# Transformer layer with convolution, linear attention, attention and mixture of experts

A Trainium2 kernel in Tile, and a series of changes to it. Each change is traced through the code, then its result is given.

The kernel runs one layer over 256 tokens of width 2048. Input projections stream weight halves through the five slots of tag `slot`, split weights and activations into high and low parts and multiply them on PE, while generators in `tasks` (gate, linear attention, convolution, attention) advance through `pump`. Routing then sorts the 32 experts into the ranks of `GROUPS`; `gather` builds token rows with selection matmuls, and `experts` loads gate, up and down weights by DMA, multiplies, and adds results back through `scatter`. At group 10 the weights reuse the last five tiles of `ring`, and a load is skipped by `cond` when its rank has no tokens. The framework derives waits from tile accesses, releases a tile after its last accessor, and leaves PE in written order inside `tc.manual_schedule`.

## The inputs

The reference program's inputs, by name, type and shape:

~~~text
x: float32 [1, 256, 2048]
p: float32 [1, 1, 256, 256]
w_in: float32 [1, 2048, 5648]
conf_dw_w: float32 [1, 31, 512]
conf_dw_b: float32 [1, 512]
conf_ln_g: float32 [1, 512]
conf_ln_b: float32 [1, 512]
gla_w_g2: float32 [1, 16, 256]
gla_b_g2: float32 [1, 256]
gla_norm_g: float32 [1, 128]
sc_conv_w: float32 [1, 3, 512]
mix_scale: float32 [1, 2048]
w_out: float32 [1, 2048, 2048]
rel_bias: float32 [32, 8]
ln1_g: float32 [1, 2048]
ln1_b: float32 [1, 2048]
router_g_w: float32 [1, 2048, 4]
router_g_b: float32 [1, 4]
router_e_w: float32 [1, 2048, 32]
router_e_b: float32 [1, 32]
exp_w_gate: float32 [1, 32, 2048, 256]
exp_w_up: float32 [1, 32, 2048, 256]
exp_w_down: float32 [1, 32, 256, 2048]
ple_w_gate: float32 [1, 2048, 2048]
ple_b_gate: float32 [1, 2048]
ple_w_proj: float32 [1, 256, 2048]
ln2_g: float32 [1, 2048]
ln2_b: float32 [1, 2048]
~~~

## The kernel

This version passes the check below. Parts that the changes do not touch are left out, as marked.

~~~python
import math
from contextlib import ExitStack
import numpy as np
import concourse.bass as bass
import concourse.tile as tile
from concourse import mybir
from concourse._compat import with_exitstack
F32 = mybir.dt.float32
F32R = mybir.dt.float32r
I32 = mybir.dt.int32
AF = mybir.ActivationFunctionType
ALU = mybir.AluOpType
AX = mybir.AxisListType
ET = mybir.EngineType
PSUM = bass.MemoryType.PSUM
DRAM = bass.MemoryType.DRAM
P = 128
T = 256
NT = T // P
D = 2048
KT = D // P
NE = 32
DE = 256
ALPHA = 2.0 ** 0.25
LN_EPS = 1e-5
RMS_EPS = 1e-6
NEG = -1.0e30
BLOCKS = dict(v=1536, qk=1024, r=2064, cg=512, ca=0, cq=2576, ck=3088, cv=3600, sc=4624, sh=5136, sb=4112)
CHUNK = 32
GROUPS = [range(8, 12), range(12, 16), range(16, 20), [2, 3], range(20, 24), [0],
          range(24, 28), [4, 5], [1], [6, 7], range(28, 32)]
EXTRA = [[0], [1], [2], [3, 4], [5, 6, 8, 9], range(10, 14), range(14, 18)]
class Columns:
    def __init__(self):
        self.parts, self.at, self.n = [], {}, 0
    def add(self, name, a):
        a = np.asarray(a, np.float32)
        full = np.zeros((P, a.shape[1]), np.float32)
        full[:a.shape[0]] = a
        self.parts.append(full)
        self.at[name] = (self.n, a.shape[1])
        self.n += a.shape[1]
    def array(self):
        return np.ascontiguousarray(np.concatenate(self.parts, axis=1))
def _shape_tables():
    i = np.arange(P)
# ... lines 47 to 49 left out
    lasting.add("io", np.tile(np.arange(256), (P, 1)))
    lasting.add("i32", np.tile(np.arange(32), (P, 1)))
    lasting.add("r32", np.tile(32 - np.arange(32), (P, 1)))
    lasting.add("r32p", 32 - i[:, None])
    lasting.add("sid", i[:, None] + P * np.arange(18)[None, :])
    base, cap, over = np.zeros(32), np.zeros(32), np.zeros(32)
    for g, ranks in enumerate(GROUPS):
        for q, r in enumerate(ranks):
            cap[r] = P // len(ranks)
            base[r] = g * P + q * cap[r]
    for g, ranks in enumerate(EXTRA):
        for q, r in enumerate(ranks):
            over[r] = (len(GROUPS) + g) * P + q * P // len(ranks)
    lasting.add("tab", np.tile(np.concatenate([base, cap, over - cap - base]), (P, 1)))
    early.add("gm", (i[:, None] <= i[None, :]) & (i[:, None] // CHUNK == i[None, :] // CHUNK))
# ... lines 65 to 72 left out
    early.add("lc", np.tile(np.where(mult > 0, np.log(np.maximum(mult, 1)), NEG), (8, 1)))
    return lasting, early
def _layout(inp):
    lasting, early = _shape_tables()
    by_k = lambda w: w.reshape(KT, P, -1).transpose(1, 0, 2).reshape(P, -1)
    vec = lambda a: np.asarray(a).reshape(-1, P).T
    gla = Columns()
    for name in ("conf_dw_w", "conf_dw_b", "conf_ln_g", "conf_ln_b", "mix_scale", "gla_b_g2", "gla_norm_g",
                 "sc_conv_w", "ln1_g", "ln1_b"):
        lasting.add(name, vec(inp[name]))
    lasting.add("g16", np.asarray(inp["ln1_g"]).reshape(P, KT))
    lasting.add("b16", np.asarray(inp["ln1_b"]).reshape(P, KT))
    lasting.add("rbias", np.tile(np.concatenate([inp["router_g_b"][0], inp["router_e_b"][0]]), (P, 1)))
    vecs = np.zeros((2, 32, 512), np.float32)
    vecs[:, :20] = np.concatenate([np.asarray(inp[n]).reshape(4, 512) for n in
                                   ("ple_b_gate", "ln1_g", "ln1_b", "ln2_g", "ln2_b")])
    lasting.add("wr", by_k(np.concatenate([inp["router_g_w"][0], inp["router_e_w"][0]], axis=1)))
    w_in = np.asarray(inp["w_in"])[0]
    gla.add("wgl", by_k(w_in[:, 2048:2064]))
    gla.add("wg2", inp["gla_w_g2"][0])
    gla.add("relb", inp["rel_bias"])
    tiles = lambda w: w.reshape(2, 8, P, 512).transpose(0, 2, 1, 3)
    by_cols = lambda w: np.stack([tiles(w[:, c:c + 512]) for c in range(0, D, 512)])
    return {
        "vecs": vecs.reshape(64, 512), "lasting": lasting.array(), "early": early.array(), "gla": gla.array(),
        "xT": np.asarray(inp["x"])[0].T.reshape(KT, P, T).transpose(1, 0, 2),
        "x": inp["x"], "pT": np.asarray(inp["p"])[0, 0].T.reshape(2, P, T).transpose(1, 0, 2),
        "w_in": np.stack([tiles(w_in[:, c:c + 512]) for c in BLOCKS.values()]),
        "w_out": by_cols(np.asarray(inp["w_out"])[0]), "ple_w_gate": by_cols(np.asarray(inp["ple_w_gate"])[0]),
        "exp_w_gu": np.concatenate([inp["exp_w_gate"][0], inp["exp_w_up"][0]], axis=2),
        "exp_w_down": np.asarray(inp["exp_w_down"])[0], "ple_w_proj": np.asarray(inp["ple_w_proj"])[0],
    }, (lasting.at, early.at, gla.at)
@with_exitstack
def trunk(ctx, tc, where, vecs_d, lasting, early, gla, xT, x, pT_d, w_in, w_out, ple_w_gate, exp_w_gu, exp_w_down, ple_w_proj, out):
    nc = tc.nc
    V, S, G, PE = nc.vector, nc.scalar, nc.gpsimd, nc.tensor
    x, out = x[0], out[0]
    at_l, at_e, at_g = where
    cp = ctx.enter_context(tc.tile_pool(name="c", bufs=1))
    bx = ctx.enter_context(tc.tile_pool(name="bx", bufs=2))
    bm = ctx.enter_context(tc.tile_pool(name="bm", bufs=2))
    sl = ctx.enter_context(tc.tile_pool(name="sl", bufs=5))
    wk = ctx.enter_context(tc.tile_pool(name="wk", bufs=8))
    sm = ctx.enter_context(tc.tile_pool(name="sm", bufs=1))
    dr = ctx.enter_context(tc.tile_pool(name="dr", bufs=1, space=DRAM))
    phase = ctx.enter_context(ExitStack())
    st = phase.enter_context(tc.tile_pool(name="st", bufs=8, reuse_waits="tile"))
    pp = phase.enter_context(tc.tile_pool(name="pp", bufs=4, space=PSUM, reuse_waits="tile"))
    def bank(name="bank", tag="mx", bufs=None):
        return pp.tile([P, 512], F32, name=name, tag=tag, bufs=bufs)
    def work(shape, dt=F32, name="w"):
        return wk.tile(shape, dt, name=name, tag="w")
    def stage(shape, dt=F32R, name="st"):
        return st.tile(shape, dt, name=name, tag="st")
    def slot(shape, name="slot"):
        return sl.tile(shape, F32, name=name, tag="slot")
    def f32(ap):
        return ap.bitcast(F32)
    n_wr = at_l["wr"][0]
    cl = cp.tile([P, n_wr], F32, name="cl")
    wr = cp.tile([P, KT, 36], F32, name="wr", tag="wr")
    ce = work([P, early.shape[1]], name="ce")
    cg_ = work([P, gla.shape[1]], name="cg_")
    def const(name, r=P, t=None):
        a, n = (at_l if t is None else t)[name]
        return {id(None): cl, id(at_e): ce, id(at_g): cg_}[id(t)][0:r, a:a + n]
    def col(name, i=0):
        a = at_l[name][0] + i
        return cl[:, a:a + 1]
    def dww(k, cb):
        return col("conf_dw_w", k * 4 + cb)
    ident, i32, r32 = const("ident"), const("i32"), const("r32")
    ones = cp.tile([P, P], F32, name="ones")
    V.memset(ones, 1.0)
    eps_ln = cp.tile([P, 2], F32, name="eps")
    V.memset(eps_ln[:, 0:1], LN_EPS)
    V.memset(eps_ln[:, 1:2], RMS_EPS)
    def small_loads():
        nc.sync.dma_start(cl, lasting[:, 0:n_wr])
        nc.sync.dma_start(cg_, gla)
        nc.sync.dma_start(ce, early)
        nc.sync.dma_start(wr, lasting[:, n_wr:n_wr + KT * 36].rearrange("p (k c) -> p k c", k=KT))
    xin = slot([P, KT, T], "xin")
    xh = bx.tile([P, KT, T], F32R, name="xh", tag="x")
    xl = bx.tile([P, KT, T], F32R, name="xl", tag="x")
    def load_x(q):
        ks = slice(4 * q, 4 * q + 4)
        nc.sync.dma_start(xin[:, ks], xT[:, ks])
        for j in range(2):
            ks = slice(4 * q + 2 * j, 4 * q + 2 * j + 2)
            S.copy(xh[:, ks], xin[:, ks])
            V.tensor_sub(xl[:, ks], xin[:, ks], f32(xh[:, ks]))
    mh = bm.tile([P, KT, T], F32R, name="mh", tag="m")
    ml = bm.tile([P, KT, T], F32R, name="ml", tag="m")
# ... lines 167 to 169 left out
    def pump(n=1):
        debt[0] = debt[0] + n if tasks else 0
        while debt[0] >= 1 and tasks:
            try:
                next(tasks[0])
                debt[0] -= 1
            except StopIteration:
                tasks.pop(0)
        if not tasks:
            debt[0] = 0
    def drain():
        while tasks:
            pump()
    def load_half(w, name, n=2, before=None):
        s = slot([P, 8, 512], name)
        m = 8 // n
        for q in range(n):
            if before is not None:
                before(q)
            nc.sync.dma_start(s[:, m * q:m * q + m], w[:, m * q:m * q + m])
        return s
    def split(w):
        wh = stage([P, 512], F32R, "wh")
        wl = stage([P, 512], F32R, "wl")
        S.copy(wh, w)
        e = G if nsplit[0] % 3 == 2 else V
        nsplit[0] += 1
        e.tensor_sub(wl, w, f32(wh))
        return wh, wl
    def proj_ch(name, rate=1):
        w = w_in[list(BLOCKS).index(name)]
        bs = [bank(name + "0", "ps"), bank(name + "1", "ps")]
        for k in range(KT):
            if k % 8 == 0:
                s = load_half(w[k // 8], name + "w")
            wh, wl = split(s[:, k % 8, :])
            for cb in range(4):
                o = bs[cb // 2][:, (cb % 2) * T:(cb % 2 + 1) * T]
                h, l = wh[:, cb * P:(cb + 1) * P], wl[:, cb * P:(cb + 1) * P]
                PE.matmul(o, h, xh[:, k, :], start=(k == 0 and cb % 2 == 0), stop=False, skip_group_check=True)
                PE.matmul(o, h, xl[:, k, :], start=False, stop=False, skip_group_check=True)
                PE.matmul(o, l, xh[:, k, :], start=False, stop=(k == KT - 1), skip_group_check=True)
            pump(rate)
        return [bs[cb // 2][:, (cb % 2) * T:(cb % 2 + 1) * T] for cb in range(4)]
    def proj_tok(w, name, lh, ll, rate=1, first=False, order=range(KT)):
        bs = [bank(name + "0", "ps"), bank(name + "1", "ps")]
        for i, k in enumerate(order):
            if i % 8 == 0:
                if first:
                    s = load_half(w[k // 8], name + "w", 4, (lambda q: q % 2 == 0 and load_x(k // 4 + q // 2)))
                    if k:
                        small_loads()
                else:
                    s = load_half(w[k // 8], name + "w")
            wh, wl = split(s[:, k % 8, :])
            for t in range(NT):
                ts = slice(t * P, (t + 1) * P)
                PE.matmul(bs[t], lh[:, k, ts], wh, start=i == 0, stop=False)
                PE.matmul(bs[t], ll[:, k, ts], wh, start=False, stop=False)
                PE.matmul(bs[t], lh[:, k, ts], wl, start=False, stop=i == KT - 1)
            pump(rate)
        return bs
    def put_mix(kt, y):
        n = y.shape[1]
        S.copy(mh[:, kt:kt + n, :], y)
        V.tensor_sub(ml[:, kt:kt + n, :], y, f32(mh[:, kt:kt + n, :]))
    vb = proj_tok(w_in[0], "v", xh, xl, first=True)
    vv = work([P, 2, 512], name="vv")
    for t in range(NT):
        S.copy(vv[:, t, :], vb[t])
    wgl = const("wgl", t=at_g).rearrange("p (k c) -> p k c", k=KT)
    glh = stage([P, KT, 16], name="glh")
    gll = stage([P, KT, 16], name="gll")
    S.copy(glh, wgl)
    V.tensor_sub(gll, wgl, f32(glh))
    b = bank("gl")
    for k in range(KT):
        PE.matmul(b[:16, :T], glh[:, k, :], xh[:, k, :], start=k == 0, stop=False)
        PE.matmul(b[:16, :T], glh[:, k, :], xl[:, k, :], start=False, stop=False)
        PE.matmul(b[:16, :T], gll[:, k, :], xh[:, k, :], start=False, stop=k == KT - 1)
    glT = work([16, T], name="glT")
    V.tensor_copy(glT, b[:16, :T])
    e12 = work([P, 2, 2, T], name="e12")
    e34 = work([P, 2, 2, T], name="e34")
    dec = cp.tile([P, 16], F32, name="dec")
    def v4(a):
        return a.rearrange("p b (n c) -> p (b n) c", c=32)
    def gla_gate():
        zb = bank("z")
        for blk in range(2):
            PE.matmul(zb[:, blk * T:(blk + 1) * T], const("wg2", 16, at_g)[:, blk * P:(blk + 1) * P], glT, start=True, stop=True)
        zz = work([P, 2, 2, T], name="zz")
        z, az = zz[:, 0], zz[:, 1]
        for blk in range(2):
            V.tensor_scalar(z[:, blk, :], zb[:, blk * T:(blk + 1) * T], col("gla_b_g2", blk), None, op0=ALU.add)
        yield
        S.activation(az, z, AF.Abs)
        S.activation(az, az, AF.Exp, scale=-1.0)
        yield
        S.activation(az, az, AF.Ln, bias=1.0)
        V.tensor_scalar_min(z, z, 0.0)
        V.tensor_sub(az, z, az)
        yield
        cm = work([P, T], name="cm")
        V.memset(cm, 1.0)
        V.memset(cm.rearrange("p (n c) -> p n c", c=32)[:, :, 0:1], 0.0)
        V.tensor_scalar_mul(az, az, 1.0 / 16)
        yield
        bb = z
        for blk in range(2):
            V.tensor_tensor_scan(bb[:, blk, :], cm, az[:, blk, :], 0.0, ALU.mult, ALU.add)
            yield
        b4 = v4(bb)
        dd = az
        V.tensor_sub(v4(dd), b4, b4[:, :, 16:17].to_broadcast([P, 16, 32]))
        S.activation(e12[:, 0], dd, AF.Exp)
        S.activation(e12[:, 1], dd, AF.Exp, scale=-1.0)
        yield
        V.tensor_sub(v4(e34[:, 1]), b4[:, :, 31:32].to_broadcast([P, 16, 32]), b4)
        S.activation(e34[:, 0], bb, AF.Exp)
        S.activation(e34[:, 1], e34[:, 1], AF.Exp)
        V.tensor_copy(dec[:, :, None], v4(e34[:, 0])[:, :, 31:32])
        yield
    tasks.append(gla_gate())
    us = proj_ch("qk")
    drain()
# ... lines 296 to 303 left out
    def gla_state():
# ... lines 305 to 308 left out
        for hh in range(2):
            o = 64 * hh
            b = bank("st")
            for t in range(NT):
                ts = slice(t * P, (t + 1) * P)
                for blk in range(2):
                    PE.matmul(b[:, (2 * t + blk) * P:(2 * t + blk + 1) * P], kk[o:o + 64, 0, blk, ts],
                              qq[o:o + 64, 0, blk, ts], start=True, stop=True, tile_position=(o, 0))
            s_ = work([P, 4, P], name="sT")
            V.tensor_mul(s_, b.rearrange("p (h i) -> p h i", h=4),
                         const("gm", t=at_e)[:, None, :].to_broadcast([P, 4, P]))
            sT.append(s_)
            yield
        for t in range(NT):
            b = bank("kdt")
            for blk in range(2):
                PE.transpose(b[:, blk * P:(blk + 1) * P], kk[:, 1, blk, t * P:(t + 1) * P], ident)
            S.copy(kd[:, t, :], b[:, 0:256])
        yield
        for t in range(NT):
# ... lines 329 to 334 left out
        for n in range(7):
# ... lines 336 to 344 left out
            for h in range(4):
# ... lines 346 to 348 left out
                if n == 0:
                    V.tensor_copy(cur[hs, blk, vs], u)
                else:
                    V.scalar_tensor_tensor(cur[hs, blk, vs], prv[hs, blk, vs],
                                           dec[hs, blk * 8 + n:blk * 8 + n + 1], u, op0=ALU.mult, op1=ALU.add)
            n1 = n + 1
            t1, c1 = n1 // 4, n1 % 4
            for blk in range(2):
                PE.matmul(ob[t1][32 * c1:32 * c1 + 32, blk * 256:(blk + 1) * 256],
                          qq[:, 1, blk, n1 * 32:(n1 + 1) * 32], cur[:, blk, :],
                          start=False, stop=True, skip_group_check=True, tile_position=(0, 32 * c1))
            yield
    tasks.append(gla_state())
    rb = proj_ch("r")
    drain()
    sr = work([P, 4, T], name="sr")
    cg = cp.tile([P, 4], F32, name="cg")
    V.tensor_scalar(cg, const("mix_scale")[:, 4:8], col("gla_norm_g"), None, op0=ALU.mult)
    for h in range(4):
        S.activation(sr[:, h, :], rb[h], AF.Silu)
    def gla_out():
# ... lines 370 to 372 left out
        for t in range(NT):
            o_ = work([P, 2, 4, P], name="o")
            V.tensor_copy(o_[:, 0], ob[t].rearrange("p (h v) -> p h v", h=4))
            ss = sm.tile([P, 3, 4], F32, name=f"ss{t}")
# ... lines 377 to 388 left out
        for kt in range(4):
            put_mix(4 + kt, yb[:, kt:kt + 1, :])
            yield
    tasks.append(gla_out())
    gate = proj_ch("cg")
    drain()
# ... lines 395 to 398 left out
    hp = work([P, 4, T], name="hp")
    for cb in range(4):
        V.tensor_mul(hp[:, cb, :], au[cb], sg[:, cb, :])
    def conv():
        ya = work([P, 4, T], name="ya")
        for cb in range(4):
            V.tensor_scalar(ya[:, cb, :], hp[:, cb, :], dww(30, cb), col("conf_dw_b", cb), op0=ALU.mult, op1=ALU.add)
            for d in range(1, 31):
                V.scalar_tensor_tensor(ya[:, cb, d:T], hp[:, cb, 0:T - d], dww(30 - d, cb), ya[:, cb, d:T],
                                       op0=ALU.mult, op1=ALU.add)
                if d % 3 == 0:
                    yield
        b = bank("mu")
        for cb in range(4):
            PE.matmul(b[:, 0:T], ones, ya[:, cb, :], start=cb == 0, stop=cb == 3)
        V.scalar_tensor_tensor(ya, b[:, None, 0:T].to_broadcast([P, 4, T]), -1.0 / 512, ya, op0=ALU.mult, op1=ALU.add)
        yield
        sq = work([P, 4, T], name="sq")
        S.activation(sq, ya, AF.Square)
        b = bank("var")
        for cb in range(4):
            PE.matmul(b[:, 0:T], ones, sq[:, cb, :], start=cb == 0, stop=cb == 3)
        yield
        rs = work([P, 2, T], name="rs")
        S.activation(rs[:, 0], b[:, 0:T], AF.Sqrt, scale=1.0 / 512, bias=eps_ln[:, 0:1])
        V.reciprocal(rs[:, 1], rs[:, 0])
        yield
        V.tensor_mul(ya, ya, rs[:, 1:2, :].to_broadcast([P, 4, T]))
        yield
        for cb in range(4):
            S.activation(ya[:, cb, :], ya[:, cb, :], AF.Silu, scale=col("conf_ln_g", cb), bias=col("conf_ln_b", cb))
            V.tensor_scalar_mul(ya[:, cb, :], ya[:, cb, :], col("mix_scale", cb))
            yield
        for cb in range(4):
            put_mix(cb, ya[:, cb:cb + 1, :])
            yield
    def bias_table():
        gb = bank()
        PE.matmul(gb[:8, :384], const("relb", 32, at_g), const("oh", 32, at_e), start=True, stop=True)
        gv_s = work([8, 384], name="gvec")
        V.tensor_add(gv_s, gb[:8, :384], const("lc", 8, at_e))
        gdram = dr.tile([8, 384], F32, name="gdram")
        G.dma_start(gdram, gv_s)
        trev = [work([P, 4, 256], name="trev") for _ in range(2)]
        g0 = gdram[:, :]
        for j in range(2):
            G.dma_start(trev[j], bass.AP(tensor=g0.tensor, offset=g0.offset + j * 4 * 384,
                                         ap=[[1, P], [384, 4], [1, 256]]))
        return trev
    tasks.append(conv())
    cq = proj_ch("cq")
    trev = bias_table()
    q_ = work([P, 4, T], name="q_")
    for cb in range(4):
        S.activation(q_[:, cb, :], cq[cb], AF.Copy, scale=0.125)
    ck = proj_ch("ck")
    k_ = work([P, 4, T], name="k_")
    for cb in range(4):
        S.copy(k_[:, cb, :], ck[cb])
    for j in range(4):
        b = bank("bt")
        tv = trev[j // 2][:, 2 * (j % 2):2 * (j % 2) + 2, :]
        PE.matmul(b, const("aj", t=at_e), tv, start=True, stop=True)
        S.copy(tv, b.rearrange("p (h j) -> p h j", h=2))
    cv = proj_tok(w_in[list(BLOCKS).index("cv")], "cv", xh, xl)
    v_ = work([P, 2, 512], name="v_")
    for t in range(NT):
        S.copy(v_[:, t, :], cv[t])
    def attention():
        for h in range(8):
            o, blk = 64 * (h % 2), h // 2
            b = bank("s")
            PE.matmul(b[:, 0:256], q_[o:o + 64, blk, P:T], k_[o:o + 64, blk, :], start=True, stop=True,
                      tile_position=(o, 0))
            PE.matmul(b[:, 256:384], q_[o:o + 64, blk, 0:P], k_[o:o + 64, blk, 0:P], start=True, stop=True,
                      tile_position=(o, 0))
            sc_ = work([P, 384], name="sc_")
            tb = trev[h // 4][:, h % 4, :]
            mm = sm.tile([P, 3, 2], F32, name="mm", bufs=3)
# ... lines 478 to 494 left out
            pt = work([P, 384], name="pt")
            S.copy(pt, b[:, 0:384])
            if h % 2 == 0:
                cb_ = bank("co")
            PE.matmul(cb_[o:o + 64, 0:T], v_[:, 0, h * 64:(h + 1) * 64], pt[:, 0:T], start=True, stop=False,
                      skip_group_check=True, tile_position=(0, o))
            PE.matmul(cb_[o:o + 64, P:T], v_[:, 1, h * 64:(h + 1) * 64], pt[:, T:384], start=False, stop=True,
                      skip_group_check=True, tile_position=(0, o))
            yield
            if h % 2 == 1:
# ... lines 505 to 507 left out
                yield
    tasks.append(attention())
    scb = proj_ch("sc")
    s1 = work([P, 4, T], name="s1")
    for cb in range(4):
        S.copy(s1[:, cb, :], scb[cb])
    shb = proj_ch("sh")
    hd = work([P, 4, T], name="hd")
# ... lines 516 to 518 left out
    def sconv():
        for cb in range(4):
            V.tensor_scalar_mul(cd[:, cb, :], hd[:, cb, :], col("sc_conv_w", 8 + cb))
            for d in (1, 2):
                V.scalar_tensor_tensor(cd[:, cb, d:T], hd[:, cb, 0:T - d], col("sc_conv_w", 4 * (2 - d) + cb), cd[:, cb, d:T],
                                       op0=ALU.mult, op1=ALU.add)
            V.tensor_scalar_mul(cd[:, cb, :], cd[:, cb, :], col("mix_scale", 12 + cb))
            yield
# ... lines 527 to 533 left out
    stat = cp.tile([P, NT, 4, 6], F32, name="stat")
    agg = cp.tile([P, 9, NT], F32, name="agg")
    pT = cp.tile([P, 2, T], F32, name="pT", tag="pT")
    def rows(tiles, t, db):
        return tiles[t][db // 2][:, (db % 2) * 512:(db % 2 + 1) * 512]
# ... lines 539 to 551 left out
    for db in range(4):
# ... lines 553 to 557 left out
        if db == 1:
            nc.sync.dma_start(pT, pT_d)
            vecs, pick = cp.tile([64, 512], F32R, name="vecs"), cp.tile([64, 20], F32R, name="pick")
# ... lines 561 to 570 left out
    st = ctx.enter_context(tc.tile_pool(name="st2", bufs=1, reuse_waits="tile"))
    pp = ctx.enter_context(tc.tile_pool(name="pp2", bufs=2, space=PSUM, reuse_waits="tile"))
    def stage(shape, dt=F32, name="st", tag="a", bufs=3):
        return st.tile(shape, dt, name=name, tag=tag, bufs=bufs)
    NPRE = 3
    half0 = bm.tile([P, 8, 512], F32, name="plw", tag="m")
# ... lines 577 to 584 left out
    def ple_load(n=1):
        for _ in range(min(n, len(small))):
            db, i = small.pop(0)
            w = work([P, 2, 512], name="plw")
            if i < 32:
                nc.sync.dma_start(w, ple_w_gate[db, (i // 4) % 2, :, 2 * (i % 4):2 * (i % 4) + 2])
            else:
                nc.sync.dma_start(w, ple_w_proj[:, db * 512:(db + 1) * 512].rearrange("(k p) c -> p k c", p=P))
            ple_w[i] = w
    def spread(o, row, start, stop):
        PE.matmul(o, pick[:, row:row + 1].to_broadcast([64, P]), vecs, start=start, stop=stop,
                  skip_group_check=True)
# ... lines 597 to 622 left out
    x1T = bm.tile([P, KT, T], F32, name="x1T", tag="m")
    x1h = bx.tile([P, NT, D], F32R, name="x1h", tag="x")
    x1l = bx.tile([P, NT, D], F32R, name="x1l", tag="x")
# ... lines 626 to 640 left out
    def route(k2):
        for k in (2 * k2, 2 * k2 + 1):
            o = 64 * (k % 2)
            PE.matmul(rl[o:o + 36, 0:T], wr[:, k, :], x1T[:, k, :], start=k < 2, stop=k >= KT - 2,
                      skip_group_check=True, tile_position=(0, o))
# ... lines 646 to 682 left out
    def rt(*shape):
        n = int(np.prod(shape))
        if used[0] + n > 512:
            used[0] = 0
            rts.append(stage([P, 512], F32, name="rt", tag="y", bufs=4))
        a = rts[-1][:, used[0]:used[0] + n]
        used[0] += n
        if len(shape) == 1:
            return a
        names = "abcd"[:len(shape)]
        return a.rearrange("p (" + " ".join(names) + ") -> p " + " ".join(names),
                           **{c: v for c, v in zip(names, shape)})
# ... lines 695 to 697 left out
    def first_max(v, n):
        m, q, m2 = rt(2, 1), rt(2, n), rt(2, 1)
        V.reduce_max(m, v, axis=AX.X)
        V.tensor_tensor(q, v, m.to_broadcast([P, 2, n]), op=ALU.is_equal)
        V.tensor_mul(q, q, r32[:, None, 0:n].to_broadcast([P, 2, n]))
        V.reduce_max(m2, q, axis=AX.X)
        V.tensor_tensor(q, q, m2.to_broadcast([P, 2, n]), op=ALU.is_equal)
        return m, q
# ... lines 706 to 714 left out
    E = rt(2, 2, 32)
# ... lines 716 to 718 left out
    A = rt(2, 32)
# ... lines 720 to 734 left out
    orders = sm.tile([1, 66], I32, name="orders")
# ... lines 736 to 755 left out
    sg4 = cp.tile([P, 4], F32, name="sg4")
# ... lines 757 to 765 left out
    def selection(g0, n):
        w = n * P
        rel = sm.tile([P, 4], F32, name="rel", bufs=2)
        V.tensor_scalar_add(rel, sg4, -128.0 * g0)
        m_ = stage([P, 2, w], F32R, name="M")
        m0 = stage([P, 2, w], F32, name="M0")
        io = const("io")[:, 0:w]
        for t in range(NT):
            V.tensor_scalar(m0[:, t, :], io, rel[:, t:t + 1], None, op0=ALU.is_equal)
            V.scalar_tensor_tensor(m_[:, t, :], io, rel[:, 2 + t:3 + t], m0[:, t, :], op0=ALU.is_equal, op1=ALU.add)
        return m_
    def gather(m_, n, xg, tags=(("mx", 2),)):
        w = n * P
        per = 512 // w
        for k0 in range(0, KT, per):
            b = bank("xg", *tags[k0 // per % len(tags)])
            for j in range(per):
                o = b[:, j * w:(j + 1) * w]
                i = 0
                for t in range(NT):
                    for xx in (x1h, x1l):
                        PE.matmul(o, xx[:, t, k0 + j::KT], m_[:, t, :], start=(j == 0 and i == 0),
                                  stop=i == 3, skip_group_check=True)
                        i += 1
            for j in range(per):
                k = k0 + j
                if j % 2:
                    S.activation(xg[:, k], b[:, j * w:(j + 1) * w], AF.Identity, scale=const("g16")[:, k:k + 1],
                                 bias=const("b16")[:, k:k + 1])
                else:
                    V.tensor_scalar(xg[:, k], b[:, j * w:(j + 1) * w], const("g16")[:, k:k + 1],
                                    const("b16")[:, k:k + 1], op0=ALU.mult, op1=ALU.add)
            yield
    def gathered(n):
        return bm.tile([P, KT, n * P], F32, name="xg", tag="m")
# ... lines 801 to 812 left out
    sB = cp.tile([P, 2, T], F32, name="sB", tag="sB")
    gB = cp.tile([P, 2, T], F32, name="gB", tag="wr")
    for src, dst in ((sg4, sB), (gt.rearrange("p c t o -> p (c t o)"), gB)):
        dg = stage([P, 4, P], F32, name="diag")
        V.tensor_mul(dg, ident[:, None, :].to_broadcast([P, 4, P]), src[:, :, None].to_broadcast([P, 4, P]))
        b = bank("bc")
        PE.matmul(b, ones, dg.rearrange("p a b -> p (a b)"), start=True, stop=True)
        S.copy(dst.rearrange("p c t -> p (c t)"), b)
    trans_.close()
    def start_sum():
        for db in range(4):
            for i in range(2):
                b = bank("g1")
                spread(b, 4 + 4 * i + db, True, True)
                for t in range(NT):
                    xv = rows(xs, t, db)
                    if i:
                        V.scalar_tensor_tensor(xv, b, ALPHA, xv, op0=ALU.mult, op1=ALU.add)
                    else:
                        V.scalar_tensor_tensor(xv, b, ALPHA, xv, op0=ALU.mult, op1=ALU.mult)
                yield
    gbB = []
    def second_norm_rows():
        for i in range(2):
            gbB.append([work([P, 1024], name="gbB") for _ in range(2)])
            for db in range(4):
                b = bank("bg")
                spread(b, 12 + 4 * i + db, True, True)
                S.copy(gbB[i][db // 2][:, (db % 2) * 512:(db % 2 + 1) * 512], b)
                yield
    ring = []
    def expert_slot(ne, name, g):
        if g == 10:
            a = ring.pop(0)
            ring.append(a)
        else:
            a = slot([P, 4096], name)
            ring.append(a)
            del ring[:-5]
        return a
    later = []
    def settle(n=0):
        while len(later) > n:
            later.pop(0)()
    def experts(g, ranks, xg, xo, rate=0, last=False, ahead=None):
        ne = len(ranks)
        w = P // ne
        es_ = [nc.sync.value_load(orders[0:1, q:q + 1], min_val=0, max_val=NE - 1) for q in ranks]
        need = [{} if q < 28 or g != 10 else dict(cond=nc.sync.value_load(orders[0:1, 32 + q:33 + q], min_val=0, max_val=T) > 0)
                for q in ranks]
        sid = const("sid")[:, g:g + 1]
        mt = stage([P, T], F32R, name="MT", tag="mt", bufs=2)
        m0 = stage([P, T], F32, name="MT0")
        V.tensor_scalar(m0, sB[:, 0, :], sid, None, op0=ALU.is_equal)
        V.scalar_tensor_tensor(mt, sB[:, 1, :], sid, m0, op0=ALU.is_equal, op1=ALU.add)
        gj = stage([P, 2, T], F32, name="gj")
        gw = sm.tile([P, 1], F32, name="gw", bufs=2)
        V.scalar_tensor_tensor(gj, sB, sid, gB, op0=ALU.is_equal, op1=ALU.mult, accum_out=gw)
        gu = bank("gu", "gu", 1)
        kn = 8 // ne
        for k0 in range(0, KT, kn):
            s = expert_slot(ne, "we", g).rearrange("p (q k f) -> p q k f", q=ne, k=kn)
            for q in range(ne):
                src = exp_w_gu[bass.ds(es_[q], 1)].rearrange("o (p k) f -> p (o k) f", p=P)
                nc.sync.dma_start(s[:, q], src[:, k0:k0 + kn, :], **need[q])
            for k in range(kn):
                for q in range(ne):
                    PE.matmul(gu[q * w:(q + 1) * w, :], xg[:, k0 + k, xo + q * w:xo + (q + 1) * w], s[:, q, k, :],
                              start=k0 + k == 0, stop=k0 + k == KT - 1, skip_group_check=True,
                              tile_position=(0, q * w))
            settle()
            pump(rate)
        if ahead is not None:
            ahead = ahead()
        def fill(n=1):
            for _ in range(n):
                if ahead is None or next(ahead, 0) == 0:
                    pump(rate)
        h_ = stage([P, 2, DE], F32, name="h", tag="y", bufs=4)
        S.activation(h_[:, 0], gu[:, 0:DE], AF.Silu)
        V.scalar_tensor_tensor(h_[:, 1], h_[:, 0], gw, gu[:, DE:2 * DE], op0=ALU.mult, op1=ALU.mult)
        fill(2)
        b = bank("hT")
        for k in range(2):
            PE.transpose(b[:, k * P:(k + 1) * P], h_[:, 1, k::2], ident)
        hT = stage([P, 2, P], F32, name="hT", tag="y", bufs=4)
        S.copy(hT, b[:, 0:256].rearrange("p (k s) -> p k s", k=2))
        fill()
        wd = D // ne
        for d0 in range(0, D, wd):
            s = expert_slot(ne, "wd", g).rearrange("p (q k d) -> p q k d", q=ne, k=2)
            for q in range(ne):
                src = exp_w_down[bass.ds(es_[q], 1)].rearrange("o (p k) d -> p (o k) d", p=P)
                nc.sync.dma_start(s[:, q], src[:, :, d0:d0 + wd], **need[q])
            for db in range(d0 // 512, (d0 + wd) // 512):
                y = bank("y", "y", 3)
                c0 = db * 512 - d0
                for k in range(2):
                    for q in range(ne):
                        PE.matmul(y[q * w:(q + 1) * w, :], hT[:, k, q * w:(q + 1) * w], s[:, q, k, c0:c0 + 512],
                                  start=k == 0, stop=k == 1, skip_group_check=True, tile_position=(0, q * w))
                yh = stage([P, 512], F32R, name="yh", tag="y", bufs=4)
                yl = stage([P, 512], F32R, name="yl", tag="y", bufs=4)
                S.copy(yh, y)
                V.tensor_sub(yl, y, f32(yh))
                def scatter(db=db, yh=yh, yl=yl):
                    for t in range(NT):
                        o = bank("sc", "y", 3)
                        PE.matmul(o, mt[:, t * P:(t + 1) * P], yh, start=True, stop=False)
                        PE.matmul(o, mt[:, t * P:(t + 1) * P], yl, start=False, stop=True)
                        V.tensor_add(rows(acc, t, db), rows(acc, t, db), o)
                    if last:
                        for t in range(NT):
                            V.bn_stats(stat[:, t, db, :], rows(acc, t, db))
                later.append(scatter)
                settle(0 if last else 1)
                fill()
        if ahead is not None:
            for _ in ahead:
                pass
    def group(g, rate=0, **kw):
        g0 = g & ~1
        ahead = None
        if g % 2:
            def ahead():
                xgs[g0 + 2] = gathered(2)
                return gather(selection(g0 + 2, 2), 2, xgs[g0 + 2])
        experts(g, GROUPS[g], xgs[g0], (g - g0) * P, rate, ahead=ahead, **kw)
    def gather_now(g, n):
        xg = gathered(n)
        for _ in gather(selection(g, n), n, xg):
            pass
        return xg
    RT = [1.33, 1.33, 1.33, 1, 1]
    RT += [0.5] * (11 - len(RT))
    tasks.insert(0, start_sum())
    tasks.append(second_norm_rows())
    man = ExitStack()
    man.enter_context(tc.manual_schedule(engines={ET.PE}))
# ... lines 952 to 956 left out
    man.close()
    ov = stage([1, 34], F32, name="ov")
    V.tensor_copy(ov[:, 0:32], orders[:, 32:64])
    V.tensor_sub(ov[:, 0:32], ov[:, 0:32], const("tab", 1)[:, 32:64])
    V.reduce_max(ov[:, 32:33], ov[:, 0:32], axis=AX.X)
    V.tensor_scalar(ov[:, 32:33], ov[:, 32:33], 0.0, 1.0, op0=ALU.max, op1=ALU.min)
    V.tensor_copy(orders[:, 64:65], ov[:, 32:33])
    flag = nc.values_load(orders[0:1, 64:65], min_val=0, max_val=1, skip_runtime_bounds_check_because="0 or 1")
    with tc.If(flag > 0):
        for i, ranks in enumerate(EXTRA):
            experts(11 + i, ranks, gather_now(11 + i, 1), 0, last=i == len(EXTRA) - 1)
            settle()
    S.activation(agg[:, 8], eps_ln, AF.Sqrt)
# ... lines 970 to 984 left out
_OUTS = [((1, T, D), 'float32')]
def kernel(**inputs):
# ... lines 987 to 991 left out
    for name, a in laid.items():
        a = np.ascontiguousarray(a)
        arrays[f"in_{name}_dram"] = a
        args.append(nc.dram_tensor(f"in_{name}_dram", a.shape, mybir.dt.from_np(a.dtype), kind="ExternalInput").ap())
    for i, (shape, dtype) in enumerate(_OUTS):
        dt = mybir.dt.from_np(np.dtype(dtype))
        args.append(nc.dram_tensor(f"out_{i}_dram", shape, dt, kind="ExternalOutput").ap())
# ... lines 999 to 1003 left out
~~~

## The check

Each version is built for the chip and then run in the instruction-level simulator with its race detector on. The run must end, and the outputs must be finite and agree with the reference within bounds. A version can fail by a data race (a PSUM bank conflict among them), a semaphore race, a deadlock, NaN or inf, wrong values, a read of memory that it has not written, or a refusal by the build. The simulator fills memory that was never written with NaN and refuses most reads of bytes that still belong to an earlier tile. Tile gives a tile its slot at its first write; tiles of one tag take their slots in the order in which the code first writes them, while other ready work may be reordered; a deadlock over slots is found when the kernel is built.

## Change 1, to the kernel above

~~~diff
--- before.py
+++ after.py
@@ -900,10 +900,10 @@
         fill()
         wd = D // ne
         for d0 in range(0, D, wd):
-            s = expert_slot(ne, "wd", g).rearrange("p (q k d) -> p q k d", q=ne, k=2)
+            s = slot([P, ne, 2, wd], "wd")
             for q in range(ne):
                 src = exp_w_down[bass.ds(es_[q], 1)].rearrange("o (p k) d -> p (o k) d", p=P)
-                nc.sync.dma_start(s[:, q], src[:, :, d0:d0 + wd], **need[q])
+                nc.sync.dma_start(s[:, q], src[:, :, d0:d0 + wd])
             for db in range(d0 // 512, (d0 + wd) // 512):
                 y = bank("y", "y", 3)
                 c0 = db * 512 - d0
~~~

The change gives the down-projection weights a new `slot` tile in every group and loads them without the `cond` of `need`, while the gate and up weights still go through `expert_slot`. Two things are to be checked: whether each tile that `ring` hands out at `g == 10` still owns its slot when written and read, and whether every `wd` tile finds one of the five slots free at its first write.

`expert_slot` now serves only the gate and up loads, so `ring` keeps the last five `we` tiles. Group 8 is `[1]`, where `kn` is 8, and takes two of them; group 9 is `[6, 7]`, where `kn` is 4, and takes four. At `g == 10` the list holds group 8's second `we` tile and all four of group 9, and the eight loads of group 10 pop each at least once. A tile is released after its last accessor, so these five own their slots until `gu` matmuls of group 10 have read them.

After its four `we` tiles group 9 reaches `s = slot([P, ne, 2, wd], "wd")`. Tag `slot` has `bufs=5`, and 1 + 4 = 5 are held, so the DMA into the first `wd` tile has no slot. The slots come free only through `gu` matmuls of group 10. `tc.manual_schedule(engines={ET.PE})` keeps PE in written order, and there group 9's `y` matmuls stand earlier; they read the `wd` tile that cannot be written. The circle is closed.

Verdict: it deadlocks.

Result: the version deadlocked.

~~~text
DeadlockException: Deadlock detected!
Tile wd_7181 (needed by I-7182, InstDMACopy from kernel.py::906) is waiting for a slot of tag 'slot' of pool 'sl' (bufs=5); all of that tag's slots are held by we_6981, we_7079, we_7098, we_7109, we_7120.
If the tiles on a line above must be live at the same time, raise bufs= for their tag or give some of them another tag.
  line 999, in kernel: with tile.TileContext(nc, schedule_with_timeline_sim=True) as tc:
~~~

## Change 2, to the kernel above

~~~diff
--- before.py
+++ after.py
@@ -840,16 +840,6 @@
                 spread(b, 12 + 4 * i + db, True, True)
                 S.copy(gbB[i][db // 2][:, (db % 2) * 512:(db % 2 + 1) * 512], b)
                 yield
-    ring = []
-    def expert_slot(ne, name, g):
-        if g == 10:
-            a = ring.pop(0)
-            ring.append(a)
-        else:
-            a = slot([P, 4096], name)
-            ring.append(a)
-            del ring[:-5]
-        return a
     later = []
     def settle(n=0):
         while len(later) > n:
@@ -858,8 +848,6 @@
         ne = len(ranks)
         w = P // ne
         es_ = [nc.sync.value_load(orders[0:1, q:q + 1], min_val=0, max_val=NE - 1) for q in ranks]
-        need = [{} if q < 28 or g != 10 else dict(cond=nc.sync.value_load(orders[0:1, 32 + q:33 + q], min_val=0, max_val=T) > 0)
-                for q in ranks]
         sid = const("sid")[:, g:g + 1]
         mt = stage([P, T], F32R, name="MT", tag="mt", bufs=2)
         m0 = stage([P, T], F32, name="MT0")
@@ -871,10 +859,10 @@
         gu = bank("gu", "gu", 1)
         kn = 8 // ne
         for k0 in range(0, KT, kn):
-            s = expert_slot(ne, "we", g).rearrange("p (q k f) -> p q k f", q=ne, k=kn)
+            s = slot([P, ne, kn, 2 * DE], "we")
             for q in range(ne):
                 src = exp_w_gu[bass.ds(es_[q], 1)].rearrange("o (p k) f -> p (o k) f", p=P)
-                nc.sync.dma_start(s[:, q], src[:, k0:k0 + kn, :], **need[q])
+                nc.sync.dma_start(s[:, q], src[:, k0:k0 + kn, :])
             for k in range(kn):
                 for q in range(ne):
                     PE.matmul(gu[q * w:(q + 1) * w, :], xg[:, k0 + k, xo + q * w:xo + (q + 1) * w], s[:, q, k, :],
@@ -900,10 +888,10 @@
         fill()
         wd = D // ne
         for d0 in range(0, D, wd):
-            s = expert_slot(ne, "wd", g).rearrange("p (q k d) -> p q k d", q=ne, k=2)
+            s = slot([P, ne, 2, wd], "wd")
             for q in range(ne):
                 src = exp_w_down[bass.ds(es_[q], 1)].rearrange("o (p k) d -> p (o k) d", p=P)
-                nc.sync.dma_start(s[:, q], src[:, :, d0:d0 + wd], **need[q])
+                nc.sync.dma_start(s[:, q], src[:, :, d0:d0 + wd])
             for db in range(d0 // 512, (d0 + wd) // 512):
                 y = bank("y", "y", 3)
                 c0 = db * 512 - d0
~~~

The change removes `ring`, `expert_slot` and `need`, so every group, the last one included, takes new `slot` tiles and loads all its expert weights unconditionally. Two things are to be checked: whether the five slots of tag `slot` come free in the order in which the `we` and `wd` tiles are first written, and whether the DMAs fill every element of `s` that the matmuls read.

A group of `ne` ranks takes 2 × `ne` `we` tiles and `ne` `wd` tiles, which is 12, 6 or 3 tiles of tag `slot`, with `bufs=5`. A `we` tile is read only by the `gu` matmuls of its own `k0` pass, a `wd` tile only by the `y` matmuls of its own `d0` pass. Without `ring` no later group names an old tile. Each `we` or `wd` tile has all its readers earlier in PE's order than the readers of the next one, and they need nothing from the new tile: `y` has three banks, and `settle(0 if last else 1)` leaves at most one scatter holding two of four `y` stage buffers. The slots of these tiles come free in first-write order.

`s[:, q]` is loaded for every `q` in `range(ne)`, with `kn` × 512 or 2 × `wd` elements, so all 4096 elements per partition are written. The matmuls index `k` below `kn`, and `c0:c0 + 512` inside `wd`. No load carries `cond`, and `es_` stays within 0 to `NE - 1`. A rank without tokens gets some expert's finite weights, while its `gw` and its rows of `mt` are 0.

Verdict: it passes the check.

Result: the version passed the check.

## Change 3, to the kernel above

~~~diff
--- before.py
+++ after.py
@@ -408,16 +408,23 @@
                                        op0=ALU.mult, op1=ALU.add)
                 if d % 3 == 0:
                     yield
+        def total(v):
+            u = work([P, 2, T], name="u")
+            G.tensor_add(u, v[:, 0:2], v[:, 2:4])
+            G.tensor_add(u[:, 0], u[:, 0], u[:, 1])
+            return u[:, 0]
+        u = total(ya)
+        yield
         b = bank("mu")
-        for cb in range(4):
-            PE.matmul(b[:, 0:T], ones, ya[:, cb, :], start=cb == 0, stop=cb == 3)
+        PE.matmul(b[:, 0:T], ones, u, start=True, stop=True)
         V.scalar_tensor_tensor(ya, b[:, None, 0:T].to_broadcast([P, 4, T]), -1.0 / 512, ya, op0=ALU.mult, op1=ALU.add)
         yield
         sq = work([P, 4, T], name="sq")
         S.activation(sq, ya, AF.Square)
+        u = total(sq)
+        yield
         b = bank("var")
-        for cb in range(4):
-            PE.matmul(b[:, 0:T], ones, sq[:, cb, :], start=cb == 0, stop=cb == 3)
+        PE.matmul(b[:, 0:T], ones, u, start=True, stop=True)
         yield
         rs = work([P, 2, T], name="rs")
         S.activation(rs[:, 0], b[:, 0:T], AF.Sqrt, scale=1.0 / 512, bias=eps_ln[:, 0:1])
@@ -445,6 +452,8 @@
             G.dma_start(trev[j], bass.AP(tensor=g0.tensor, offset=g0.offset + j * 4 * 384,
                                          ap=[[1, P], [384, 4], [1, 256]]))
         return trev
+    def backwards(a):
+        return a.rearrange("p (t i) -> p t i", t=NT)[:, :, ::-1]
     tasks.append(conv())
     cq = proj_ch("cq")
     trev = bias_table()
~~~

The change adds the four channel blocks of `ya` and `sq` on GpSimd into a tile `u`, sums each over partitions with one matmul instead of four, and defines an uncalled helper `backwards`. Two things are to be checked: whether the eight slots of tag `w` suffice for both `u` tiles among the tiles then live, and whether `u[:, 0]` holds the full four-block sum when `PE.matmul` reads it.

Tag `w` has eight slots. `conv` yields ten times for each of four blocks, and a projection pumps 16 times, so `total(ya)` is step 41, the ninth of `cv`, before `v_` is written. Then `ya`, two `trev` tiles, `q_` and `k_` still have readers to come; `hp` had its last in step 40. The first `u` is the sixth tile and ends with the `mu` matmul. At the second, `sq` has joined, which makes seven. The last printed reader of `ce` is the `aj` matmul before `cv`, and even with `ce` there are eight. The slots suffice.

The first `G.tensor_add` leaves blocks 0 + 2 in `u[:, 0]` and 1 + 3 in `u[:, 1]`; the second adds these in place. Page "GPSIMD Engine Reference" of the Trainium skill says that each core works on its own 16 partitions, so neither add reads another core's output. All operands are in SBUF. The tracked write of `u` orders `PE.matmul` behind both adds, and `ones` sums the 128 partitions, giving the total of the four accumulated matmuls. `backwards` is never called.

Verdict: it passes the check.

Result: the version passed the check.

## Change 4, to the kernel above

~~~diff
--- before.py
+++ after.py
@@ -88,8 +88,8 @@
                                    ("ple_b_gate", "ln1_g", "ln1_b", "ln2_g", "ln2_b")])
     lasting.add("wr", by_k(np.concatenate([inp["router_g_w"][0], inp["router_e_w"][0]], axis=1)))
     w_in = np.asarray(inp["w_in"])[0]
-    gla.add("wgl", by_k(w_in[:, 2048:2064]))
-    gla.add("wg2", inp["gla_w_g2"][0])
+    gla.add("wgl", by_k(np.pad(w_in[:, 2048:2064], ((0, 0), (0, 16)))))
+    gla.add("wg2", np.tile(np.pad(inp["gla_w_g2"][0], ((0, 16), (0, 0))), (4, 1)))
     gla.add("relb", inp["rel_bias"])
     tiles = lambda w: w.reshape(2, 8, P, 512).transpose(0, 2, 1, 3)
     by_cols = lambda w: np.stack([tiles(w[:, c:c + 512]) for c in range(0, D, 512)])
@@ -238,17 +238,13 @@
     for t in range(NT):
         S.copy(vv[:, t, :], vb[t])
     wgl = const("wgl", t=at_g).rearrange("p (k c) -> p k c", k=KT)
-    glh = stage([P, KT, 16], name="glh")
-    gll = stage([P, KT, 16], name="gll")
-    S.copy(glh, wgl)
-    V.tensor_sub(gll, wgl, f32(glh))
     b = bank("gl")
     for k in range(KT):
-        PE.matmul(b[:16, :T], glh[:, k, :], xh[:, k, :], start=k == 0, stop=False)
-        PE.matmul(b[:16, :T], glh[:, k, :], xl[:, k, :], start=False, stop=False)
-        PE.matmul(b[:16, :T], gll[:, k, :], xh[:, k, :], start=False, stop=k == KT - 1)
-    glT = work([16, T], name="glT")
-    V.tensor_copy(glT, b[:16, :T])
+        o = 32 * (k % 4)
+        PE.matmul(b[o:o + 32, :T], wgl[:, k, :], xin[:, k, :], start=k < 4, stop=k >= KT - 4, skip_group_check=True,
+                  tile_position=(0, o))
+    glT = work([P, T], name="glT")
+    V.tensor_copy(glT, b[:, :T])
     e12 = work([P, 2, 2, T], name="e12")
     e34 = work([P, 2, 2, T], name="e34")
     dec = cp.tile([P, 16], F32, name="dec")
@@ -257,7 +253,7 @@
     def gla_gate():
         zb = bank("z")
         for blk in range(2):
-            PE.matmul(zb[:, blk * T:(blk + 1) * T], const("wg2", 16, at_g)[:, blk * P:(blk + 1) * P], glT, start=True, stop=True)
+            PE.matmul(zb[:, blk * T:(blk + 1) * T], const("wg2", P, at_g)[:, blk * P:(blk + 1) * P], glT, start=True, stop=True)
         zz = work([P, 2, 2, T], name="zz")
         z, az = zz[:, 0], zz[:, 1]
         for blk in range(2):
~~~

The change computes the gate's low-rank projection from unsplit `wgl` and `xin` in four 32-column tiles, and lets a padded, fourfold `wg2` add the four partial sums. Two things are to be checked: whether each quadrant of `b` starts its own accumulation and is fully written before the copy to `glT`, and whether `xin` keeps its slot until the last matmul reads it.

`o = 32 * (k % 4)` sends `k` = 0 to 3 to partitions 0, 32, 64 and 96, each with `start` true, and `k` = 12 to 15 close them. Each quadrant thus gets four matmuls, one of them starting. Page "PSUM — Partial Sum Buffer" of the Trainium skill says that a starting matmul clears the written bits of its bank only in the quadrants it writes, so no start disturbs another sum. The padded `wgl` has 32 columns per `k`, so four times 32 rows fill all 128 partitions of `b[:, :T]`, and the tracked reads place the copy after all 16 matmuls. Rows 16 to 31 of each quadrant are 0, as are the matching rows of `wg2`; its four copies add the four partial sums.

`xin` is the first `slot` tile; two `vw` halves follow, then two of `qk`, making five. The sixth is the first half of `r`, written after the `gl` matmuls in the code, and these read only what `load_x` and `small_loads` bring in, both issued within the `v` projection. `xin` keeps its slot until they have read it. `cg_` grows to 512 + 256 columns plus `relb`, within the 1024 of other `w` tiles.

Verdict: it passes the check.

Result: the version passed the check.

## Change 5, to the kernel above

~~~diff
--- before.py
+++ after.py
@@ -858,8 +858,6 @@
         ne = len(ranks)
         w = P // ne
         es_ = [nc.sync.value_load(orders[0:1, q:q + 1], min_val=0, max_val=NE - 1) for q in ranks]
-        need = [{} if q < 28 or g != 10 else dict(cond=nc.sync.value_load(orders[0:1, 32 + q:33 + q], min_val=0, max_val=T) > 0)
-                for q in ranks]
         sid = const("sid")[:, g:g + 1]
         mt = stage([P, T], F32R, name="MT", tag="mt", bufs=2)
         m0 = stage([P, T], F32, name="MT0")
@@ -871,10 +869,10 @@
         gu = bank("gu", "gu", 1)
         kn = 8 // ne
         for k0 in range(0, KT, kn):
-            s = expert_slot(ne, "we", g).rearrange("p (q k f) -> p q k f", q=ne, k=kn)
+            s = slot([P, ne, kn, 2 * DE], "we")
             for q in range(ne):
                 src = exp_w_gu[bass.ds(es_[q], 1)].rearrange("o (p k) f -> p (o k) f", p=P)
-                nc.sync.dma_start(s[:, q], src[:, k0:k0 + kn, :], **need[q])
+                nc.sync.dma_start(s[:, q], src[:, k0:k0 + kn, :])
             for k in range(kn):
                 for q in range(ne):
                     PE.matmul(gu[q * w:(q + 1) * w, :], xg[:, k0 + k, xo + q * w:xo + (q + 1) * w], s[:, q, k, :],
@@ -900,10 +898,10 @@
         fill()
         wd = D // ne
         for d0 in range(0, D, wd):
-            s = expert_slot(ne, "wd", g).rearrange("p (q k d) -> p q k d", q=ne, k=2)
+            s = slot([P, ne, 2, wd], "wd")
             for q in range(ne):
                 src = exp_w_down[bass.ds(es_[q], 1)].rearrange("o (p k) d -> p (o k) d", p=P)
-                nc.sync.dma_start(s[:, q], src[:, :, d0:d0 + wd], **need[q])
+                nc.sync.dma_start(s[:, q], src[:, :, d0:d0 + wd])
             for db in range(d0 // 512, (d0 + wd) // 512):
                 y = bank("y", "y", 3)
                 c0 = db * 512 - d0
~~~

The change makes `experts` take new `slot` tiles for all weights and load them without `need`, leaving `ring` and `expert_slot` defined but uncalled. Two things are to be checked: whether at `g == 10` each new `we` and `wd` tile gets a slot whose earlier readers have finished, and whether the new tile shapes cover exactly what the DMAs write and the matmuls read for each `ne`.

Group 9 is `[6, 7]` and takes four `we` and two `wd` tiles; group 10 has four ranks and takes eight and four. When the first `we` tile of group 10 is written, the five newest tiles are three `we` and two `wd` tiles of group 9. Their only readers are `gu` and `y` matmuls of group 9, which stand earlier in PE's order and use nothing of group 10. As they finish, their slots pass on, and the same holds inside group 10, where each tile serves one pass of `k0` or `d0`. `ring` stays empty and prolongs no tile's life.

For `ne` = 4, 2, 1 the `we` shape has `kn` = 2, 4, 8 rows of 512, and `wd` is 512, 1024, 2048. Each product is 4096 elements per partition. `src[:, k0:k0 + kn, :]` and `src[:, :, d0:d0 + wd]` have the shapes of `s[:, q]`, and every `q` is loaded without a condition. The reads `s[:, q, k, :]` and `c0:c0 + 512` stay inside what was written. An empty rank's weights are finite, and its `gw` of 0 removes them.

Verdict: it passes the check.

Result: the version passed the check.

## Change 6, to the kernel above

~~~diff
--- before.py
+++ after.py
@@ -28,7 +28,7 @@
 BLOCKS = dict(v=1536, qk=1024, r=2064, cg=512, ca=0, cq=2576, ck=3088, cv=3600, sc=4624, sh=5136, sb=4112)
 CHUNK = 32
 GROUPS = [range(8, 12), range(12, 16), range(16, 20), [2, 3], range(20, 24), [0],
-          range(24, 28), [4, 5], [1], [6, 7], range(28, 32)]
+          range(24, 28), [1], [4, 5], [6, 7], range(28, 32)]
 EXTRA = [[0], [1], [2], [3, 4], [5, 6, 8, 9], range(10, 14), range(14, 18)]
 class Columns:
     def __init__(self):
~~~

The change swaps two entries of `GROUPS`, so that rank 1 runs as group 7 and ranks 4 and 5 as group 8. Two things are to be checked: whether `base`, `cap` and `over` in `tab` agree with the rows that `selection`, `sid` and `experts` use for each group, and whether `ring` holds five tiles that still own their slots when group 10 begins.

`base` and `cap` are filled by `enumerate(GROUPS)`, so rank 1 gets base 7 × 128 = 896 and cap 128, and ranks 4 and 5 get 1024 and 1088 with cap 64. `over` uses only `EXTRA` and `len(GROUPS)`, which stays 11. `experts` takes `GROUPS[g]` and `const("sid")[:, g:g + 1]`, rows 128 × `g` onward, split at `q * w` with `w = P // ne`: 128 rows for rank 1, 64 each for 4 and 5. `selection` subtracts 128 × `g0`, and `xo` is 128 for group 7 and 0 for group 8. Table and use follow the same index.

Every expert weight tile passes through `expert_slot`. Group 9 is still `[6, 7]` and makes four `we` and two `wd` tiles, so `ring` holds its last five; no tile of groups 7 or 8 remains. The sixth tile of group 9 finds the slot of its first, whose matmuls are over. Group 10 makes 12 requests that cycle these five and takes no new slot, so all remain owned. Group 9 filled them without `cond`, so a load skipped in group 10 leaves written, finite weights, which a `gw` of 0 cancels.

Verdict: it passes the check.

Result: the version passed the check.

## Change 7, to the kernel above

~~~diff
--- before.py
+++ after.py
@@ -871,7 +871,7 @@
         gu = bank("gu", "gu", 1)
         kn = 8 // ne
         for k0 in range(0, KT, kn):
-            s = expert_slot(ne, "we", g).rearrange("p (q k f) -> p q k f", q=ne, k=kn)
+            s = slot([P, ne, kn, 2 * DE], "we")
             for q in range(ne):
                 src = exp_w_gu[bass.ds(es_[q], 1)].rearrange("o (p k) f -> p (o k) f", p=P)
                 nc.sync.dma_start(s[:, q], src[:, k0:k0 + kn, :], **need[q])
~~~

The change gives the gate and up weights a new `slot` tile in every group, keeping their conditional loads, while the down weights still go through `expert_slot`. Two things are to be checked: whether at `g == 10` every element of `s` that the `gu` matmuls read has been written in that tile, whatever `need` decides, and whether the tiles `ring` holds own their slots when reused.

Group 10 covers ranks 28 to 31, so each `need[q]` there carries a `cond` on `orders[0:1, 32 + q:33 + q]` being above 0. A rank with no tokens skips its DMA into `s[:, q]`, but the `gu` matmuls read `s[:, q, k, :]` for every `q`. `s` is now a new tile, so no other write fills that part.

`ring` now holds only `wd` tiles: two of group 7, one of group 8, two of group 9. Group 10 pops the first four, so these keep four of the five slots from their first write on. Group 9's second `wd` tile is not popped, and it ends with group 9's `y` matmuls. The first `we` tile of group 10 takes its slot, the only one free, and the later `we` tiles follow one by one, so no circle arises.

The first read of an empty rank's part of that `we` tile meets bytes still belonging to group 9's second `wd` tile, and the simulator refuses it. A chip would read old finite weights there, and `gw` of 0 would cancel them.

Verdict: it reads memory that it has not written, or goes out of bounds.

Result: the version read memory that it had not written, or went out of bounds.

~~~text
RuntimeError: Attempt to read data for sbuf tensor we_7382 (id: 901) accessed memory that's potentially conflicting with
  - wd_7232 (line 128, id: 892)
~~~
